# Serialising the per-block inverse stage of the paired triangular solve in phase B

A Trainium2 kernel in Tile, reviewed for correctness before it was run.

## The reference

~~~python
import math
import jax
import jax.numpy as jnp
from jax import lax
import numpy as np
D_MODEL = 1024
BATCH = 1
SEQ = 2048
DEPTH = 1
DEC_BATCH = 1
DEC_SEQ = 32
PAST_LEN = 1024
CHUNK = 64
BAND_CHUNKS = 8
ATT_WINDOW = BAND_CHUNKS * CHUNK
A_HEADS = 8
A_HEAD_DIM = D_MODEL // 16
A_WIDTH = A_HEADS * A_HEAD_DIM
REL_MAX = 128
N_REL = (CHUNK - 1) + REL_MAX + 1
B_HEADS = 8
B_HEAD_DIM = D_MODEL // 16
B_WIDTH = B_HEADS * B_HEAD_DIM
B_QKV = 3 * B_WIDTH
CONV_W = 4
GDN_CHUNK = 64
SPLIT_SIZES = (A_WIDTH, A_WIDTH, A_WIDTH, A_WIDTH, B_QKV, B_WIDTH, B_HEADS, B_HEADS, D_MODEL, D_MODEL)
IN_DIM = 4 * A_WIDTH + B_QKV + B_WIDTH + 2 * B_HEADS + 2 * D_MODEL
ALPHA = (2 * DEPTH) ** 0.25
BETA = (8 * DEPTH) ** -0.25
LN_EPS = 1e-5
NORM_EPS = 1e-6
kernel_name = 'hybrid_chunkband_gdn_streaming_step'
def layer_norm(x, g, b):
    xf = x.astype(jnp.float32)
    mu = jnp.mean(xf, axis=-1, keepdims=True)
    var = jnp.mean(jnp.square(xf - mu), axis=-1, keepdims=True)
    y = (xf - mu) * lax.rsqrt(var + LN_EPS) * g.astype(jnp.float32) + b.astype(jnp.float32)
    return y.astype(x.dtype)
def split_projection(p):
    cuts = np.cumsum(SPLIT_SIZES)[:-1].tolist()
    return jnp.split(p, cuts, axis=-1)
def l2_normalize(z):
    zf = z.astype(jnp.float32)
    return zf * lax.rsqrt(jnp.sum(zf * zf, axis=-1, keepdims=True) + NORM_EPS)
def band_attention(q, k, v, q_pos, k_pos, k_valid, rel_bias):
    s = jnp.einsum('bqhd,bkhd->bhqk', q, k).astype(jnp.float32) * (A_HEAD_DIM ** -0.5)
    rel = jnp.clip(q_pos[:, None] - k_pos[None, :], -(CHUNK - 1), REL_MAX) + (CHUNK - 1)
    s = s + rel_bias[:, rel].astype(jnp.float32)[None]
    s = jnp.where(k_valid[None, None, None, :], s, -1e30)
    p = jax.nn.softmax(s, axis=-1)
    return jnp.einsum('bhqk,bkhd->bqhd', p.astype(v.dtype), v)
def chunk_band_attention(q, k, v, rel_bias):
    bsz, t, h, d = q.shape
    n_chunks = t // CHUNK
    band = ATT_WINDOW + CHUNK
    pad = ((0, 0), (ATT_WINDOW, 0), (0, 0), (0, 0))
    kp = jnp.pad(k, pad)
    vp = jnp.pad(v, pad)
    q_blocks = jnp.moveaxis(q.reshape(bsz, n_chunks, CHUNK, h, d), 1, 0)
    k_offs = jnp.arange(band, dtype=jnp.int32)
    q_offs = jnp.arange(CHUNK, dtype=jnp.int32)
    def one_chunk(args):
        c, q_blk = args
        start = c * CHUNK
        k_blk = lax.dynamic_slice_in_dim(kp, start, band, axis=1)
        v_blk = lax.dynamic_slice_in_dim(vp, start, band, axis=1)
        k_pos = start - ATT_WINDOW + k_offs
        q_pos = start + q_offs
        return band_attention(q_blk, k_blk, v_blk, q_pos, k_pos, k_pos >= 0, rel_bias)
    o = lax.map(one_chunk, (jnp.arange(n_chunks, dtype=jnp.int32), q_blocks))
    return jnp.moveaxis(o, 0, 1).reshape(bsz, t, h, d)
def causal_conv(x_full, w, t):
    acc = x_full[:, 0:t] * w[0]
    for i in range(1, CONV_W):
        acc = acc + x_full[:, i:i + t] * w[i]
    return acc
def gated_delta_rule(q, k, v, g, beta, s0):
    f32 = jnp.float32
    bsz, t, h, dk = q.shape
    dv = v.shape[-1]
    blk = min(t, GDN_CHUNK)
    nb = t // blk
    def to_blocks(z):
        z = z.astype(f32).reshape((bsz, nb, blk, h) + z.shape[3:])
        return jnp.moveaxis(jnp.swapaxes(z, 2, 3), 1, 0)
    qb = to_blocks(q)
    kb = to_blocks(k)
    vb = to_blocks(v)
    gb = to_blocks(g)
    bb = to_blocks(beta)
    gc = jnp.cumsum(gb, axis=-1)
    causal = jnp.tril(jnp.ones((blk, blk), dtype=bool))
    strict = jnp.tril(jnp.ones((blk, blk), dtype=f32), -1)
    decay = jnp.exp(jnp.where(causal, gc[..., :, None] - gc[..., None, :], -jnp.inf))
    k_beta = kb * bb[..., None]
    v_beta = vb * bb[..., None]
    m = jnp.einsum('nbhid,nbhjd->nbhij', k_beta, kb) * decay * strict
    eye = jnp.eye(blk, dtype=f32)
    t_inv = lax.linalg.triangular_solve(eye + m, jnp.broadcast_to(eye, m.shape),
                                        left_side=True, lower=True, unit_diagonal=True)
    u = jnp.einsum('nbhij,nbhjd->nbhid', t_inv, v_beta)
    w = jnp.einsum('nbhij,nbhjd->nbhid', t_inv, k_beta * jnp.exp(gc)[..., None])
    qk = jnp.einsum('nbhid,nbhjd->nbhij', qb, kb) * decay
    def step(s, blk_in):
        q_c, k_c, u_c, w_c, gc_c, qk_c = blk_in
        v_new = u_c - jnp.einsum('bhld,bhde->bhle', w_c, s)
        o_c = (jnp.einsum('bhld,bhde->bhle', q_c * jnp.exp(gc_c)[..., None], s)
               + jnp.einsum('bhij,bhje->bhie', qk_c, v_new))
        g_last = gc_c[..., -1]
        k_dec = k_c * jnp.exp(g_last[..., None] - gc_c)[..., None]
        s = s * jnp.exp(g_last)[..., None, None] + jnp.einsum('bhld,bhle->bhde', k_dec, v_new)
        return s, o_c
    s_final, o = lax.scan(step, s0.astype(f32), (qb, kb, u, w, gc, qk))
    o = jnp.swapaxes(jnp.moveaxis(o, 0, 1), 2, 3).reshape(bsz, t, h, dv)
    return o, s_final
def trunk_layer(x, kv_past, conv_prev, s_prev, w_in, rel_bias, conv_w, a_log, dt_bias,
                gdn_norm_w, w_branch_a, w_branch_b, w_out, ln_g, ln_b):
    f32 = jnp.float32
    bsz, t, _ = x.shape
    qa, ka, va, za, qkv_b, zb, a_b, b_b, gate_a, gate_b = split_projection(x @ w_in)
    qa = qa.reshape(bsz, t, A_HEADS, A_HEAD_DIM)
    ka = ka.reshape(bsz, t, A_HEADS, A_HEAD_DIM)
    va = va.reshape(bsz, t, A_HEADS, A_HEAD_DIM)
    if kv_past is None:
        oa = chunk_band_attention(qa, ka, va, rel_bias)
        keep = min(ATT_WINDOW, t)
        new_k = ka[:, t - keep:]
        new_v = va[:, t - keep:]
    else:
        k_past, v_past = kv_past
        n_past = k_past.shape[1]
        k_all = jnp.concatenate([k_past.astype(ka.dtype), ka], axis=1)
        v_all = jnp.concatenate([v_past.astype(va.dtype), va], axis=1)
        q_pos = PAST_LEN + jnp.arange(t, dtype=jnp.int32)
        k_pos = PAST_LEN - n_past + jnp.arange(n_past + t, dtype=jnp.int32)
        oa = band_attention(qa, k_all, v_all, q_pos, k_pos, jnp.ones((n_past + t,), dtype=bool), rel_bias)
        new_k = ka
        new_v = va
    ya = (oa.reshape(bsz, t, A_WIDTH) * jax.nn.silu(za)) @ w_branch_a
    xp = jnp.concatenate([conv_prev.astype(qkv_b.dtype), qkv_b], axis=1)
    new_conv = xp[:, -(CONV_W - 1):]
    c = jax.nn.silu(causal_conv(xp, conv_w, t))
    qb, kb, vb = jnp.split(c, 3, axis=-1)
    qb = l2_normalize(qb.reshape(bsz, t, B_HEADS, B_HEAD_DIM)) * (B_HEAD_DIM ** -0.5)
    kb = l2_normalize(kb.reshape(bsz, t, B_HEADS, B_HEAD_DIM))
    vb = vb.reshape(bsz, t, B_HEADS, B_HEAD_DIM)
    g = -jnp.exp(a_log.astype(f32)) * jax.nn.softplus(a_b.astype(f32) + dt_bias.astype(f32))
    beta = jax.nn.sigmoid(b_b.astype(f32))
    ob, s_new = gated_delta_rule(qb, kb, vb, g, beta, s_prev)
    ob = ob * lax.rsqrt(jnp.mean(ob * ob, axis=-1, keepdims=True) + NORM_EPS) * gdn_norm_w.astype(f32)
    ob = ob.astype(x.dtype).reshape(bsz, t, B_WIDTH)
    yb = (ob * jax.nn.silu(zb)) @ w_branch_b
    mix = jax.nn.sigmoid(gate_a) * ya + jax.nn.sigmoid(gate_b) * yb
    y = layer_norm(ALPHA * x + mix @ w_out, ln_g, ln_b)
    return y, (new_k, new_v, new_conv, s_new.astype(x.dtype))
def setup_inputs(seed: int = 0) -> dict:
    key = jax.random.key(seed)
    ks = jax.random.split(key, 24)
    nrm = jax.random.normal
    n_cache = min(ATT_WINDOW, PAST_LEN)
    x_prompt = nrm(ks[0], (BATCH, SEQ, D_MODEL), jnp.float32)
    x_sample = nrm(ks[1], (DEC_BATCH, DEC_SEQ, D_MODEL), jnp.float32)
    cache_attn_k = nrm(ks[2], (DEPTH, DEC_BATCH, n_cache, A_HEADS, A_HEAD_DIM), jnp.float32)
    cache_attn_v = nrm(ks[3], (DEPTH, DEC_BATCH, n_cache, A_HEADS, A_HEAD_DIM), jnp.float32) * BETA
    state_conv = nrm(ks[4], (DEPTH, DEC_BATCH, CONV_W - 1, B_QKV), jnp.float32)
    state_gdn = nrm(ks[5], (DEPTH, DEC_BATCH, B_HEADS, B_HEAD_DIM, B_HEAD_DIM), jnp.float32) * 0.05
    ln0_g = 1.0 + 0.05 * nrm(ks[6], (D_MODEL,), jnp.float32)
    ln0_b = 0.02 * nrm(ks[7], (D_MODEL,), jnp.float32)
    col_scale = np.ones((IN_DIM,), np.float32)
    col_scale[2 * A_WIDTH:3 * A_WIDTH] = BETA
    v_off = 4 * A_WIDTH + 2 * B_WIDTH
    col_scale[v_off:v_off + B_WIDTH] = BETA
    w_in = nrm(ks[8], (DEPTH, D_MODEL, IN_DIM), jnp.float32) * (D_MODEL ** -0.5) * jnp.asarray(col_scale)
    rel_bias = 0.5 * nrm(ks[9], (DEPTH, A_HEADS, N_REL), jnp.float32)
    conv_w = nrm(ks[10], (DEPTH, CONV_W, B_QKV), jnp.float32) * (CONV_W ** -0.5)
    a_log = jnp.log(jax.random.uniform(ks[11], (DEPTH, B_HEADS), jnp.float32, 1.0, 16.0))
    dt = jnp.exp(jax.random.uniform(ks[12], (DEPTH, B_HEADS), jnp.float32, math.log(1e-3), math.log(1e-1)))
    dt_bias = dt + jnp.log(-jnp.expm1(-dt))
    gdn_norm_w = 1.0 + 0.05 * nrm(ks[13], (DEPTH, B_HEAD_DIM), jnp.float32)
    w_branch_a = nrm(ks[14], (DEPTH, A_WIDTH, D_MODEL), jnp.float32) * (A_WIDTH ** -0.5) * BETA
    w_branch_b = nrm(ks[15], (DEPTH, B_WIDTH, D_MODEL), jnp.float32) * (B_WIDTH ** -0.5) * BETA
    w_out = nrm(ks[16], (DEPTH, D_MODEL, D_MODEL), jnp.float32) * (D_MODEL ** -0.5) * BETA
    ln_g = 1.0 + 0.05 * nrm(ks[17], (DEPTH, D_MODEL), jnp.float32)
    ln_b = 0.02 * nrm(ks[18], (DEPTH, D_MODEL), jnp.float32)
    return {'x_prompt': x_prompt, 'x_sample': x_sample,
            'cache_attn_k': cache_attn_k, 'cache_attn_v': cache_attn_v,
            'state_conv': state_conv, 'state_gdn': state_gdn,
            'ln0_g': ln0_g, 'ln0_b': ln0_b, 'w_in': w_in, 'rel_bias': rel_bias,
            'conv_w': conv_w, 'a_log': a_log, 'dt_bias': dt_bias, 'gdn_norm_w': gdn_norm_w,
            'w_branch_a': w_branch_a, 'w_branch_b': w_branch_b, 'w_out': w_out,
            'ln_g': ln_g, 'ln_b': ln_b}
def reference(x_prompt, x_sample, cache_attn_k, cache_attn_v, state_conv, state_gdn,
              ln0_g, ln0_b, w_in, rel_bias, conv_w, a_log, dt_bias, gdn_norm_w,
              w_branch_a, w_branch_b, w_out, ln_g, ln_b):
    hp = layer_norm(x_prompt, ln0_g, ln0_b)
    hs = layer_norm(x_sample, ln0_g, ln0_b)
    n_prompt = x_prompt.shape[0]
    conv_zero = jnp.zeros((n_prompt, CONV_W - 1, B_QKV), x_prompt.dtype)
    s_zero = jnp.zeros((n_prompt, B_HEADS, B_HEAD_DIM, B_HEAD_DIM), jnp.float32)
    kp_list = []
    vp_list = []
    cp_list = []
    sp_list = []
    ks_list = []
    vs_list = []
    cs_list = []
    ss_list = []
    for l in range(DEPTH):
        params = (w_in[l], rel_bias[l], conv_w[l], a_log[l], dt_bias[l], gdn_norm_w[l],
                  w_branch_a[l], w_branch_b[l], w_out[l], ln_g[l], ln_b[l])
        hp, (k_p, v_p, c_p, s_p) = trunk_layer(hp, None, conv_zero, s_zero, *params)
        hs, (k_s, v_s, c_s, s_s) = trunk_layer(hs, (cache_attn_k[l], cache_attn_v[l]),
                                               state_conv[l], state_gdn[l], *params)
        kp_list.append(k_p)
        vp_list.append(v_p)
        cp_list.append(c_p)
        sp_list.append(s_p)
        ks_list.append(k_s)
        vs_list.append(v_s)
        cs_list.append(c_s)
        ss_list.append(s_s)
    return (hp, hs,
            jnp.stack(kp_list), jnp.stack(vp_list), jnp.stack(cp_list), jnp.stack(sp_list),
            jnp.stack(ks_list), jnp.stack(vs_list), jnp.stack(cs_list), jnp.stack(ss_list))
_drawn_inputs = setup_inputs
def setup_inputs(seed=0):
    import zlib
    import numpy as np
    out = dict(_drawn_inputs(seed))
    spreads = {}
    factors = {'cache_attn_k': 8.0,
     'cache_attn_v': 8.0,
     'rel_bias': 8.0,
     'gdn_norm_w': 8.0,
     'w_branch_a': 8.0,
     'ln_b': 2.909}
    for name, (base, spread) in spreads.items():
        noise = np.random.default_rng([zlib.crc32(name.encode()), seed]).standard_normal(out[name].shape)
        drawn = base * np.exp(spread * noise) if base else spread * noise
        out[name] = jnp.asarray(drawn.astype(out[name].dtype))
    for name, factor in factors.items():
        out[name] = (out[name] * factor).astype(out[name].dtype)
    return out
~~~

## The kernel before

This version deadlocked:

~~~text
DeadlockException: Deadlock detected!
Tile tu_2337 (needed by I-2338, InstDMACopy from kernel.py::220) is waiting for a slot of tag 'tu' (without tag= or offset=, a tile's tag is its name) of pool 'bp0' (bufs=1); all of that tag's slots are held by tu_2301.
If the tiles on a line above must be live at the same time, raise bufs= for their tag or give some of them another tag.
  line 2004, in kernel: with _tile.TileContext(nc) as tc:
~~~

Parts that the change does not touch are left out, as marked.

~~~python
import heapq
import math
from collections import deque
from contextlib import ExitStack
import concourse.bass as bass
import concourse.tile as tile
from concourse import mybir
from concourse._compat import with_exitstack
from concourse.masks import make_identity
F32 = mybir.dt.float32
F32R = mybir.dt.float32r
F16 = mybir.dt.float16
I32 = mybir.dt.int32
AF = mybir.ActivationFunctionType
ALU = mybir.AluOpType
AX = mybir.AxisListType
PSUM = bass.MemoryType.PSUM
DRAM = bass.MemoryType.DRAM
P = 128
D = 1024
KD = D // P
SEQ = 2048
DEC = 32
T = SEQ + DEC
HALF = SEQ // 2
NH = 8
NP = NH // 2
HD = 64
CH = 64
BAND = 512
KEYS = BAND + P
NREL = 192
GCOLS = SEQ + CH
ALPHA = 2.0 ** 0.25
LN_EPS = 1e-5
NORM_EPS = 1e-6
NEG = -1e30
NEVER = -1e37
PLN = 14.0 * math.log(2.0)
VTOP = 1024.0
SMALL = 2.0 ** -15
NQK = 4
NPAR, NSIDE = 4, 3
HEAD, TAIL = [2, 3], [6, 6]
AHEAD = 100.0
SPREAD = 20.0
HOP_PE, HOP, HOP_SAME = 0.1, 0.2, 0.12
FILL = [1, 1, 2, 1]
ORDER = [(0, 0), (0, 1), (0, 2), None]
# ... lines 50 to 52 left out
MARGIN = 1.6
LEAD = 5.0
BLOCKS = [
# ... lines 56 to 58 left out
FIRST = [
# ... lines 60 to 62 left out
AB_BLOCKS = [[(0, 512, 0), (512, 512, 0)], [(0, 512, 0), (512, 512, 0), (HALF, DEC, 0)]]
HCOLS = [HALF, HALF + DEC]
HS = (slice(0, HD), slice(HD, P))
# ... lines 66 to 207 left out
def trunk(ctx: ExitStack, tc: tile.TileContext, x_p, x_s, cache_k, cache_v, st_conv, st_gdn,
# ... lines 209 to 213 left out
    V = Engine(flow, nc.vector, "V")
    S = Engine(flow, nc.scalar, "S")
    G = Engine(flow, nc.gpsimd, "G")
    PE = Engine(flow, nc.tensor, "PE")
    nc.scalar.preload_act_table_set("exp_and_others")
    def dma(dst, src, eng=nc.sync):
# ... lines 220 to 225 left out
        return flow.transfer("SP" if eng is nc.sync else "S", n)
    def gate(n):
        return Gate(flow, n)
    def places(n):
# ... lines 230 to 232 left out
    const = ctx.enter_context(tc.tile_pool(name="const", bufs=1))
    psum = ctx.enter_context(tc.tile_pool(name="psum", bufs=1, space=PSUM))
    dram = ctx.enter_context(tc.tile_pool(name="dram", bufs=1, space=DRAM))
    banks = {"pj": 2, "b": 2}
    bank = {k: gate(n) for k, n in banks.items()}
    bank_pool = {k: psum for k in banks}
    def open_banks(stack, name, **more):
        pool = stack.enter_context(tc.tile_pool(name=name, bufs=1, space=PSUM, reuse_waits="tile"))
        for k, n in more.items():
            banks[k], bank[k], bank_pool[k] = n, gate(n), pool
    def pt(tag):
        return bank_pool[tag].tile([P, 512], F32, tag=tag, bufs=banks[tag], name=tag)
    g_dram = [dram.tile([NP, P, T], F32, name=f"g{b}") for b in range(2)]
    sig_dram = [[dram.tile([P, T], F32, name=f"sig{b}{f}") for f in range(KD)] for b in range(2)]
    z_dram = [dram.tile([P, SEQ], F32, name=f"z{p}") for p in range(NP)]
    gc_dram = dram.tile([NH, GCOLS], F32, name="gc_dram")
    ext_row = dram.tile([NH, 768], F32, name="ext_row")
    ext_dram = [dram.tile([P, 768], F32, name=f"ext_dram{h}") for h in range(NH)]
    kst_dram = [dram.tile([P, 2, BAND], F16, name=f"kst_d{p}") for p in range(NP)]
    v_dram = [dram.tile([P, BAND], F32, name=f"v_d{p}") for p in range(NP)]
    ident = const.tile([P, P], F32, name="ident")
    make_identity(nc, ident[:])
    ln0gT = const.tile([P, KD], F32, name="ln0gT")
    ln0bT = const.tile([P, KD], F32, name="ln0bT")
    cwT = const.tile([P, 12, 4], F32, name="cwT")
    gnw = const.tile([P, 1], F32, name="gnw")
    alog = const.tile([NH, 1], F32, name="alog")
    dtb = const.tile([NH, 1], F32, name="dtb")
    nalog = const.tile([NH, 1], F32, name="nalog")
    state = const.tile([P, NP, HD], F32, name="state")
    state_s = const.tile([P, NP, HD], F32, name="state_s")
    carry = const.tile([P, 12, 3], F32, name="carry")
    carry_s = const.tile([P, 12, 3], F32, name="carry_s")
    expo = const.tile([P, 2, 8], F32, name="expo")
    mhalf = const.tile([P, 8], F32, name="mhalf")
    one_c = const.tile([P, 1], F32, name="one_c")
    tiny = const.tile([P, P], F32, name="tiny")
    h_scale = const.tile([P, 4], F32, name="h_scale")
    w_sq = const.tile([P, 1], F32, name="w_sq")
    w_scale = const.tile([P, 49], F32, name="w_scale")
    w_inv = const.tile([P, 49], F32, name="w_inv")
    w_half = const.tile([P, 49], F32, name="w_half")
    sel = const.tile([P, 2], F32, name="sel")
    mv = const.tile([P, SEQ // P + 1, 2], F32, name="mv")
# ... lines 277 to 290 left out
    def norm_params(sp):
        prm0 = sp.tile([2 * KD, P], F32, name="prm0")
# ... lines 293 to 301 left out
        top = sp.tile([P, 2, KD], F32, name="top")
# ... lines 303 to 313 left out
    def setup(sp):
        prm = sp.tile([85, P], F32, name="prm")
# ... lines 316 to 345 left out
    def setup2(sp):
        rr = sp.tile([NH, NREL], F32, name="rr")
        yield dma(rr[:], rel_rev)
        ext = sp.tile([NH, 768], F32, name="ext")
# ... lines 350 to 359 left out
    hpool = ctx.enter_context(tc.tile_pool(name="hpool", bufs=1, side="right"))
    wpool = front.enter_context(tc.tile_pool(name="wpool", bufs=1, side="right"))
# ... lines 362 to 365 left out
    h_ready, l_ready = ([[mark() for _ in range(9)] for _ in range(2)] for _ in range(2))
    h_free = [gate(1), gate(1)]
    SPLIT = 512
    def build_h(half, xpool, nx):
        hT[half] = [None, None]
        ncols = HCOLS[half]
        nt = 4 - half
        x_gate, t_gate = gate(nx), gate(nt)
        freed, first = [mark(), mark()], mark()
        sizes = [SPLIT, ncols - SPLIT]
        tiles = [(n + P - 1) // P for n in sizes]
        def free(b):
            yield h_free[b]
            w = SPLIT if b == 0 else HALF + DEC - SPLIT
            hT[half][b] = [hpool.tile([P, KD, w], F16, tag=f"{x}{b}", name=f"{x}{half}{b}") for x in ("hi", "lo")]
            freed[b].done()
        def one(b, t, rows):
            c0 = t * P
            gt = half * 8 + b * 4 + t
            xt = xpool.tile([P, D], F32, tag="x", bufs=nx, name=f"x{gt}")
# ... lines 386 to 388 left out
            st = xpool.tile([P, 2, 6], F32, tag="st", bufs=nx, name=f"st{gt}")
# ... lines 390 to 403 left out
            def part(q):
# ... lines 405 to 417 left out
                tmp = xpool.tile([P, 4, P], F32, tag="tmp", bufs=nt, name=f"tmp{gt}{q}")
# ... lines 419 to 468 left out
    NRAW = 2
    raw_gate, w_gate, sig_slots = gate(NRAW), gate(2), gate(2)
    q_raw, q_w = Queue(flow), Queue(flow)
    def fetch(jobs):
        for job in jobs:
            yield raw_gate
            raw = wpool.tile([P, KD, P], F32, tag="wraw", bufs=NRAW, name="wraw")
# ... lines 476 to 484 left out
        for br, w in enumerate((w_a, w_b)):
            yield from claim_w(br)
            for k in range(NP):
                yield raw_gate
                wr = wpool.tile([P, KD, P], F32, tag="wraw", bufs=NRAW, name="wr")
# ... lines 490 to 498 left out
    def divide():
        while True:
            job, raw, t = yield from q_raw.get()
            yield w_gate
            hi = wpool.tile([P, KD, P], F16, tag="whi", bufs=2, name="whi")
            lo = wpool.tile([P, KD, P], F16, tag="wlo", bufs=2, name="wlo")
# ... lines 505 to 597 left out
    def claim_w(br):
# ... lines 599 to 605 left out
        ts = [pool.tile([P, NP, 512], F32R, tag=n, bufs=1, name=f"w{n}{br}") for n in names]
# ... lines 607 to 613 left out
    def carries():
        for src, dst in ((carry, nc_p), (carry_s, nc_s)):
            for q in range(3):
                yield sig_slots
                cr = wpool.tile([P, 512], F32, tag="sig", bufs=2, name="cr")
# ... lines 619 to 628 left out
    def job_gate(half, br, f):
        def evac(bi, c0, n, gcol, ps):
            yield sig_slots
            t = wpool.tile([P, 512], F32, tag="sig", bufs=2, name="sig")
# ... lines 633 to 640 left out
    def phase_b(half):
        stack = ExitStack()
        open_banks(stack, f"psb{half}", x=2, o=2)
        bp = stack.enter_context(tc.tile_pool(name=f"bp{half}", bufs=1, reuse_waits="tile"))
        last = half == 1
        nch_all = HALF // CH + last
        done = mark()
        def chunked(ap):
            return ap.rearrange("p (c i) -> p c i", i=CH)
        def hv(t, h):
            return t[h * HD:(h + 1) * HD]
        def bdv(t, h, nch):
            return t[h * HD:(h + 1) * HD, 0:nch, h * HD:(h + 1) * HD]
        def bcast(ap, nch):
            return ap.unsqueeze(2).to_broadcast([ap.shape[0], nch, HD])
        def diag(name, bufs):
            ts = []
            for i in range(bufs):
                t = bp.tile([P, 8, P], F32, name=f"{name}{i}")
                V.memset(t[:], 0.0)
                ts.append(t)
            return ts
        k_bd, qk_bd = (diag(n, NPAR) for n in ("k_bd", "qk_bd"))
        q_bd, kd_bd, u_bd = (diag(n, NSIDE) for n in ("q_bd", "kd_bd", "u_bd"))
        pd = [dram.tile([2, 32, 1024], F32, name=f"sol_p{half}{i}") for i in range(NP + last)]
        ud = [dram.tile([2, 32, 1024], F32, name=f"sol_u{half}{i}") for i in range(NP + last)]
        p_cs, v_ts = ([bp.tile([P, 8, HD], F32, name=f"{x}{i}") for i in range(NPAR)] for x in ("p_c", "v_t"))
        col = bp.tile([P, 2, NP, nch_all], F32, name="col")
        negc = bp.tile([P, NP, nch_all], F32, name="negc")
        decay_done = mark()
        class Block:
            pass
        def block(p, b):
            k = Block()
            k.p, k.b = p, b
            k.qk_ready, k.v_ready, k.z_ready, k.ready = mark(), mark(), mark(), mark()
            k.prep, k.side, k.out = mark(), mark(), mark()
            if p is None:
                k.nch = NP
                k.gcol, k.beta = col[:, 0, :, nch_all - 1], col[:, 1, :, nch_all - 1]
                k.negc = negc[:, :, nch_all - 1]
                k.state = [state_s[:, q, :] for q in range(NP)]
            else:
                cs = slice(8 * b, 8 * b + 8)
                k.nch = 8
                k.gcol, k.beta = col[:, 0, p, cs], col[:, 1, p, cs]
                k.negc = negc[:, p, cs]
                k.state = [state[:, p, :]] * 8
            return k
        blocks = [[block(p, b) for b in range(2)] for p in range(NP)]
        sample = block(None, 0) if last else None
        order = [k for pair in blocks for k in pair]
        if last:
            order.append(sample)
            sample.qk = bp.tile([P, 2, NP * CH], F32, name="qk_s")
            sample.v = bp.tile([P, NP * CH], F32, name="v_s")
            sample.z = bp.tile([P, NP, DEC], F32, name="z_s")
            G.memset(sample.qk[:], 0.0)
            G.memset(sample.v[:], 0.0)
        for n, k in enumerate(order):
            k.n = n
        raw_slots, qk_slots, v_slots = gate(2), gate(NQK), gate(2)
        par_slots, side_slots, u_slots, p_slots, vt_slots = (places(n) for n in (NPAR, NSIDE, NSIDE, NPAR, NPAR))
        e_slot, tail_slot = gate(1), gate(2)
        todo, decays, q_sys = Queue(flow), Queue(flow), Queue(flow)
        def job_ab():
            raw = raw_s = None
            def decay(bi, c0, n):
                w = max(n, CH)
                ab = raw[:, c0:c0 + w] if bi < 2 else raw_s[:, 0:w]
                t1 = bp.tile([P, 512], F32, tag="ex", bufs=1, name="row1")[0:NH]
                t2 = bp.tile([P, 8, HD], F32, tag="e_in", bufs=1, name="row2")[0:NH].rearrange("p c i -> p (c i)")
                yield tail_slot
                reset = bp.tile([P, 512], F32, tag="po", bufs=2, name="reset")[0:NH]
                G.memset(reset, 1.0)
                G.memset(chunked(reset)[:, :, 0:1], 0.0)
                if n < w:
                    V.memset(t2[:, n:w], 0.0)
                a = ab[0:NH, 0:n]
                be = ab[32:40, 0:n]
                V.tensor_scalar(out=be, in0=be, scalar1=0.5, scalar2=0.5, op0=ALU.mult, op1=ALU.add)
                V.scalar_tensor_tensor(out=t1[:, 0:n], in0=a, scalar=-1.0, in1=a, op0=ALU.mult, op1=ALU.min)
                yield
                S.activation(out=t1[:, 0:n], in_=t1[:, 0:n], func=AF.Exp)
                S.activation(out=t1[:, 0:n], in_=t1[:, 0:n], func=AF.Ln, bias=one_c[0:NH])
                yield
                V.scalar_tensor_tensor(out=t2[:, 0:n], in0=a, scalar=0.0, in1=t1[:, 0:n], op0=ALU.max, op1=ALU.add)
                V.tensor_scalar(out=t2[:, 0:n], in0=t2[:, 0:n], scalar1=nalog[:], scalar2=None, op0=ALU.mult)
                V.tensor_tensor_scan(out=ab[0:NH, 0:w], data0=reset[:, 0:w], data1=t2[:, 0:w], initial=0.0,
                                     op0=ALU.mult, op1=ALU.add)
                tail_slot.give()
                yield
                t = dma(gc_dram[:, half * HALF + c0:half * HALF + c0 + w], ab[0:NH, 0:w])
                nb, cb = w // CH, c0 // CH
                yield bank["b"]
                cps = pt("b")[:, 0:nb * 40].rearrange("p (c r) -> p c r", r=40)
                for c in range(nb):
                    for h in range(2):
                        PE.matmul(cps[HS[h], c, :], ab[0:40, c * CH:(c + 1) * CH], ident[0:40, 0:40],
                                  start=True, stop=True)
                yield
                for qn, r0 in ((0, 0), (1, 32)):
                    for h in range(2):
                        V.tensor_copy(col[HS[h], qn, :, cb:cb + nb],
                                      cps[HS[h], :, r0 + h:r0 + NH:2].rearrange("p c n -> p n c"))
                bank["b"].give()
                yield
                nv = negc[:, :, cb:cb + nb]
                S.activation(out=nv, in_=col[:, 0, :, cb:cb + nb], func=AF.Exp)
                V.tensor_scalar(out=nv, in0=nv, scalar1=-1.0, scalar2=None, op0=ALU.mult)
                if bi == len(AB_BLOCKS[half]) - 1:
                    yield t
                    decay_done.done()
            def evac(bi, c0, n, gcol, ps):
                nonlocal raw, raw_s
                if bi == 0:
                    raw = bp.tile([P, 2, 32, 32], F32, tag="sys_p", bufs=1, name="ab")[:, 0].rearrange("p j i -> p (j i)")
                    G.memset(raw[0:40, 0:HALF], 0.0)
                    if last:
                        raw_s = bp.tile([P, CH], F32, name="ab_s")
                        V.memset(raw_s[:], 0.0)
                ab = raw[:, c0:c0 + n] if bi < 2 else raw_s[:, 0:n]
                inv = w_inv[:, 48:49]
                S.activation(out=ab[0:40], in_=ps[HD:HD + 40, 0:n], func=AF.Copy, scale=inv[HD:HD + 40])
# ... lines 765 to 774 left out
        def conv(raw, f, n, out):
            acc = bp.tile([P, 512], F32, tag="acc", bufs=1, name="acc")
# ... lines 777 to 782 left out
            e = bp.tile([P, 512], F32, tag="e", bufs=1, name="e")
# ... lines 784 to 791 left out
        def job_conv(p, i):
            f = 4 * i + p
            raw = raw_s = None
            def begin():
                nonlocal raw, raw_s
                raw = bp.tile([P, 3 + HALF], F32, tag="raw", bufs=2, name=f"raw{p}{i}")
                G.tensor_copy(raw[:, 0:3], carry[:, f, :])
                if last:
                    raw_s = bp.tile([P, 3 + DEC], F32, tag="raw_s", bufs=2, name=f"raws{p}{i}")
                    G.tensor_copy(raw_s[:, 0:3], carry_s[:, f, :])
            def finish(b):
                k = blocks[p][b]
                if i == 0:
                    yield qk_slots
                    k.qk = bp.tile([P, 2, 512], F32, tag="qk", bufs=NQK, name=f"qk{p}{b}")
                if i == 2:
                    yield v_slots
                    k.v = bp.tile([P, 512], F32, tag="v", bufs=2, name=f"v{p}{b}")
# ... lines 810 to 836 left out
        def job_z(p):
            def evac(bi, c0, n, gcol, ps):
                m = min(n, HALF - c0)
                yield sig_slots
                t = wpool.tile([P, 512], F32, tag="sig", bufs=2, name="zb")
# ... lines 842 to 859 left out
        def prep():
            yield decay_done
            for k in order:
                yield e_slot
                nch = k.nch
                n = nch * CH
                gcb = k.gcb = bp.tile([P, 512], F32, tag="gcb", bufs=1, name="gcb")
# ... lines 867 to 875 left out
                e_in = k.e_in = bp.tile([P, 8, HD], F32, tag="e_in", bufs=1, name="e_in")
# ... lines 877 to 885 left out
                k.sc = bp.tile([P, 4, 8], F32, tag="sc", bufs=9, name="sc")
                s_k, s_l = (k.sc[:, i, 0:nch] for i in (2, 3))
                V.tensor_tensor(out=s_k, in0=chunked(gcb[:, 0:n])[:, :, CH - 1], in1=k.gcol, op=ALU.subtract)
                ex = k.ex = bp.tile([P, 512], F32, tag="ex", bufs=1, name="ex")
# ... lines 890 to 923 left out
        def side(k, ss):
# ... lines 925 to 929 left out
            for h in range(2):
                V.tensor_tensor(out=bdv(k.qb, h, nch), in0=chunked(hv(k.qk, h)[:, 0, 0:n]),
                                in1=chunked(hv(k.ex, h)[:, 0:n]), op=ALU.mult)
                yield
            e_slot.give()
            swap = bp.tile([P, 2, 8], F32, tag="low", bufs=3, name="swap")
            for h in range(2):
# ... lines 937 to 968 left out
        def system(k):
# ... lines 970 to 981 left out
            ss = bp.tile([P, 2, 8], F32, tag="ss", bufs=9, name="ss")
            k.rr = bp.tile([P, 8], F32, tag="rr", bufs=9, name="rr")
# ... lines 984 to 987 left out
            inv = bp.tile([P, 8], F32, tag="inv", bufs=2, name="inv")
# ... lines 989 to 1001 left out
                pv = ps[:, 0:(g1 - g0) * P].rearrange("p (c a d) -> p c a d", a=2, d=HD)
                V.tensor_tensor(out=p_c[:, g0:g1], in0=pv[:, :, 1, :], in1=e_p[:, g0:g1], op=ALU.mult)
                yield
                for h in range(2):
                    V.tensor_tensor(out=qkb[HS[h], g0:g1, HS[h]], in0=hv(pv, h)[:, :, 0, :],
                                    in1=hv(e_in, h)[:, g0:g1], op=ALU.mult)
                bank["b"].give()
                yield
            dv = pd[k.n // 2][k.n % 2].rearrange("(c k) (j i) -> k j c i", k=4, i=32)
            for q in range(4):
                b = q % 2
                t = dma(dv[q][:, 0:nch], p_c[q * 32:q * 32 + 32, 0:nch, b * 32:b * 32 + 32])
            q_sys.put((k, t))
            flow.start(side(k, ss))
        def solve():
            while True:
                k, t = yield from q_sys.get()
                some, ts = [k], [t]
                if k.p is not None:
                    k, t = yield from q_sys.get()
                    some.append(k)
                    ts.append(t)
                nb, n = len(some), k.n // 2
                sys_p = bp.tile([P, 2, 32, 32], F32, tag="sys_p", bufs=1, name="sys_p")[:, 0:nb]
                sys_u = bp.tile([P, 2, 8, 32], F32, tag="sys_u", bufs=1, name="sys_u")[:, 0:nb]
                sys_t = bp.tile([P, 160], F32, tag="sys_t", bufs=1, name="sys_t")[:, 0:nb * 80]
                sys_t = sys_t.rearrange("p (b n) -> p b n", b=nb)
                G.memset(sys_u, 0.0)
                for g in range(4):
                    for b in range(nb):
                        G.memset(sys_u[g * 32:(g + 1) * 32, b].rearrange("p r i -> p (r i)")[:, g::36], 1.0)
                p0 = pd[n][:]
                for b, t in enumerate(ts):
                    yield t
                    ts[b] = dma(sys_p[:, b].rearrange("p j i -> p (j i)"),
                                bass.AP(p0.tensor, p0.offset + b * 32768, [[0, 4], [1024, 32], [1, 1024]]))
                for t in ts:
                    yield t
                yield from substitute(nb, sys_p, sys_u, sys_t)
                for b, k in enumerate(some):
                    for g in range(4):
                        t = dma(ud[n][b].rearrange("s (r g i) -> g s r i", g=4, i=32)[g],
                                sys_u[g * 32:(g + 1) * 32, b])
                    flow.start(inverse(k, t))
        def substitute(nb, sys_p, sys_u, sys_t):
            for j in range(31):
                nr = j // 4 + 1
                w = 31 - j
                tv = sys_t[:, :, 0:nr * w].rearrange("p b (r w) -> p b r w", w=w)
                V.tensor_tensor(out=tv,
                                in0=sys_u[:, :, 0:nr, j:j + 1].to_broadcast([P, nb, nr, w]),
                                in1=sys_p[:, :, j:j + 1, j + 1:32].to_broadcast([P, nb, nr, w]), op=ALU.mult)
                V.tensor_tensor(out=sys_u[:, :, 0:nr, j + 1:32], in0=sys_u[:, :, 0:nr, j + 1:32],
                                in1=tv, op=ALU.subtract)
                yield
        def inverse(k, t):
            k.un = yield from u_slots.take()
            k.ub = u_bd[k.un]
            nch, ub, p_c = k.nch, k.ub, k.p_c
            u0 = ud[k.n // 2][:]
            yield t
            tu = bp.tile([P, 8, 32], F32, tag="tu", bufs=1, name="tu")
            t = dma(tu[:, 0:nch], bass.AP(u0.tensor, u0.offset + k.n % 2 * 32768, [[32, P], [4096, nch], [1, 32]]))
            yield t
            tu_t = bp.tile([P, 8, 32], F32, tag="tu_t", bufs=1, name="tu_t")
            V.transpose(out=tu_t[:, 0:nch], in_=tu[:, 0:nch])
            for h in range(2):
                for b in range(2):
                    r0 = h * HD + b * 32
                    S.copy(out=ub[r0:r0 + 32, 0:nch, r0:r0 + 32], in_=tu[r0:r0 + 32, 0:nch])
            yield
            z_c = bp.tile([P, 8, 32], F32, tag="z_c", bufs=1, name="z_c")
            yield bank["b"]
            ps = pt("b")
            for h in range(2):
                r0 = h * HD
                for c in range(nch):
                    PE.matmul(ps[r0 + 32:r0 + 64, c * 32:(c + 1) * 32], p_c[r0:r0 + 32, c, 32:64], tu_t[r0:r0 + 32, c, :],
                              start=True, stop=True)
            yield
            for h in range(2):
                r0 = h * HD + 32
                S.activation(out=z_c[r0:r0 + 32, 0:nch], func=AF.Copy, scale=-1.0,
                             in_=ps[r0:r0 + 32, 0:nch * 32].rearrange("p (c i) -> p c i", i=32))
            yield
            for h in range(2):
                r0 = h * HD + 32
                for c in range(nch):
                    PE.matmul(ps[r0 - 32:r0, 256 + c * 32:256 + (c + 1) * 32], z_c[r0:r0 + 32, c, :],
                              tu[r0:r0 + 32, c, :], start=True, stop=True)
            yield
            for h in range(2):
                r0 = h * HD
                S.copy(out=ub[r0:r0 + 32, 0:nch, r0 + 32:r0 + 64],
                       in_=ps[r0:r0 + 32, 256:256 + nch * 32].rearrange("p (c i) -> p c i", i=32))
            bank["b"].give()
            p_slots.back(k.pn)
            yield k.side
            k.ready.done()
        x_banks = places(2)
        xb, ob_ = ([pt(x) for _ in range(2)] for x in "xo")
        left = [len(order)]
        def outputs(m, x, os_, vc=None, end=None):
            PE.matmul(os_, m, x, start=vc is None, stop=vc is not None)
            yield
            if vc is not None:
                S.copy(out=vc, in_=os_)
                if end:
                    end.done()
        def chain(some):
            for k in some:
                yield k.ready
                xn = yield from x_banks.take()
                sc, v_t = k.sc, k.v_t
                xs, ys, ds_ = (xb[xn][:, i * HD:(i + 1) * HD] for i in range(3))
                os_ = ob_[xn][:, 0:HD]
                for c in range(k.nch):
                    st = k.state[c]
                    vc = v_t[:, c if k.p is None else c % 4 * 2 + c // 4, :]
                    PE.matmul(xs, k.kb[:, c, :], st, start=True, stop=True)
                    yield
                    r = bp.tile([P, HD], F32, tag=f"r{xn}", bufs=2, name="r")
                    V.scalar_tensor_tensor(out=r[:], in0=xs, scalar=k.negc[:, c:c + 1], in1=vc, op0=ALU.mult, op1=ALU.add)
                    yield
                    PE.matmul(ys, k.ub[:, c, :], r[:], start=True, stop=True)
                    flow.start(outputs(k.qb[:, c, :], st, os_))
                    yield
                    vn = bp.tile([P, HD], F32, tag=f"vn{xn}", bufs=2, name="vn")
                    V.tensor_scalar(out=vn[:], in0=ys, scalar1=sc[:, 1, c:c + 1], scalar2=None, op0=ALU.mult)
                    yield
                    PE.matmul(ds_, k.kdb[:, c, :], vn[:], start=True, stop=True)
                    flow.start(outputs(k.qkb[:, c, :], vn[:], os_, vc, k.out if c == k.nch - 1 else None))
                    V.scalar_tensor_tensor(out=st, in0=st, scalar=sc[:, 3, c:c + 1], in1=ds_, op0=ALU.mult, op1=ALU.add)
                    yield
                yield k.out
                x_banks.back(xn)
                par_slots.back(k.par)
                side_slots.back(k.sn)
                u_slots.back(k.un)
                flow.start(tail(k))
        def tail(k):
            nch = k.nch
            n = nch * CH
            yield tail_slot
            sq = bp.tile([P, 512], F32, tag="po", bufs=2, name="sqo")
            S.activation(out=chunked(sq[:, 0:n]), in_=k.v_t[:, 0:nch], func=AF.Square)
            yield
            ms = bp.tile([P, 3, 8], F32, tag="ms", bufs=2, name="ms")
            m0, m1, m2 = (ms[:, i, 0:nch] for i in range(3))
            V.tensor_reduce(out=m0, in_=chunked(sq[:, 0:n]), axis=AX.X, op=ALU.add)
            lens = k.rr[:, 0:nch]
            if k.p is not None:
                m1, lens = m1.rearrange("p (j a) -> p a j", a=2), lens.rearrange("p (a j) -> p a j", a=2)
            V.tensor_scalar(out=m1, in0=lens, scalar1=0.5 * HD ** -0.5, scalar2=None, op0=ALU.mult)
            m1 = ms[:, 1, 0:nch]
            yield
            V.tensor_tensor(out=m0, in0=m0, in1=m1, op=ALU.mult)
# ... lines 1159 to 1169 left out
            if k.p is None:
                gb = bp.tile([P, NP, DEC], F32, tag="gs", bufs=1, name="gs")
# ... lines 1172 to 1184 left out
            else:
                gb = bp.tile([P, 2, 4 * CH], F32, tag="po", bufs=2, name="gb")
# ... lines 1187 to 1194 left out
                gz = bp.tile([P, 1], F32, tag="gz", bufs=2, name="gz")
# ... lines 1196 to 1206 left out
            if k.p is None:
                yield
                for q in range(NP):
                    dma(g_dram[1][q][:, SEQ:T], gb[:, q, :])
            tail_slot.give()
            left[0] -= 1
            if not left[0]:
# ... lines 1214 to 1223 left out
    def phase_a(half):
        stack = ExitStack()
        open_banks(ctx if half else stack, f"psa{half}", a=3, c=1)
        ap = stack.enter_context(tc.tile_pool(name=f"ap{half}", bufs=1, reuse_waits="tile"))
        last = half == 1
        base = BAND if last else 0
        KW = base + HALF
        done = mark()
        vf_slot, vt_slots, kst_slots, q_slots, z_slots, turn_slot = gate(1), gate(2), gate(2), gate(2), gate(1), gate(1)
        ro_slots, bias_slots, vs_slot, sample_slot = gate(2), [gate(2), gate(1)], gate(2), gate(1)
        last_block = len(BLOCKS[half]) - 1
        part_slots = gate(3)
        def divide_rows(ps, m, leave):
            yield part_slots
            hi = ap.tile([P, 512], F16, tag="ph_", bufs=3, name="rhi")
            lo = ap.tile([P, 512], F16, tag="pl_", bufs=3, name="rlo")
# ... lines 1240 to 1248 left out
        for i in range(2):
            t = ap.tile([P, 2, HALF], F16, name=f"ql{i}")
# ... lines 1251 to 1261 left out
        def biases():
            for k in pairs:
                k.bias = []
                for h in range(2):
                    yield bias_slots[h]
                    b = ap.tile([P, KEYS], F32, tag=f"bias{h}", bufs=2 - h, name=f"bias{k.p}{h}")
# ... lines 1268 to 1276 left out
        def rows_out(src, n, dst, p):
            for t in range(0, n, P):
# ... lines 1279 to 1283 left out
                ro = ap.tile([P, P], F32, tag="ro", bufs=2, name="ro")
# ... lines 1285 to 1289 left out
        def job_v(k):
            p = k.p
            vf = vt = t0 = None
            def begin():
                nonlocal vf, vt, t0
                vf = ap.tile([P, KW + DEC], F32, tag="vf", bufs=1, name=f"vf{p}")
                k.vt = vt = ap.tile([P, KW // P, 2, P], F16, tag="vt", bufs=2, name=f"vt{p}")
                t0 = dma(vf[:, 0:BAND], v_dram[p][:]) if last else 0.0
            def rest():
                if not last:
                    dma(v_dram[p][:], vf[:, HALF - BAND:HALF])
                vmax = k.vmax = ap.tile([P, 1], F32, tag="vmax", bufs=2, name="vmax")
                vsc = ap.tile([P, 1], F32, tag="vsc", bufs=2, name="vsc")
# ... lines 1303 to 1307 left out
                for t in range(0, KW // P, 4):
                    yield turn_slot
                    vs = ap.tile([P, 512], F32, tag="vs", bufs=1, name="vs")
# ... lines 1311 to 1324 left out
                if last:
# ... lines 1326 to 1330 left out
                    k.v_s = ap.tile([DEC, P], F32, tag="v_s", bufs=2, name="v_s")
# ... lines 1332 to 1345 left out
        def job_k(k):
            p = k.p
            kst = t0 = None
            def begin():
                nonlocal kst, t0
                k.kst = kst = ap.tile([P, 2, KW], F16, tag="kst", bufs=2, name=f"kst{p}")
                k.k_s = ap.tile([P, DEC], F32, tag="k_s", bufs=2, name=f"ks{p}") if last else None
                t0 = dma(kst[:, :, 0:BAND], kst_dram[p][:]) if last else 0.0
            def evac(bi, c0, n, gcol, ps):
# ... lines 1355 to 1359 left out
                def leave():
                    nonlocal kr
                    if last and c0 + n > HALF - BAND:
                        yield vs_slot
                        kr = ap.tile([P, 272], F32, tag="kr", bufs=2, name="kr")
# ... lines 1365 to 1386 left out
        def job_q(k):
            p = k.p
            qd = ql = None
            def begin():
                nonlocal qd, ql
                u = k.unit = ap.tile([P, 4], F32, tag="unit", bufs=2, name=f"unit{p}")
# ... lines 1393 to 1399 left out
                k.qd = qd = ap.tile([P, 2, HALF], F16, tag="qd", bufs=2, name=f"qd{p}")
                k.ql = ql = low_q[p % 2]
                k.q_s = ap.tile([P, DEC], F32, tag="q_s", bufs=2, name=f"qs{p}") if last else None
# ... lines 1403 to 1424 left out
        def job_z(k):
            p = k.p
            zs = None
            def begin():
                nonlocal zs
                k.zs = zs = ap.tile([P, HCOLS[half]], F32, tag="zs", bufs=1, name=f"zs{p}")
            def evac(bi, c0, n, gcol, ps):
# ... lines 1432 to 1438 left out
                if bi == last_block:
                    yield k.v
                    k.gsc = ap.tile([P, 1], F32, tag="gsc", bufs=1, name="gsc")
# ... lines 1442 to 1444 left out
        class Tile:
            pass
        og_slots, sb_slots, q_val = gate(4), [gate(2), gate(2)], [Queue(flow), Queue(flow)]
        def scores(h):
            hr = HS[h]
            for k in pairs:
# ... lines 1451 to 1453 left out
                for t in range(8):
# ... lines 1455 to 1458 left out
                    if t not in k.tiles:
                        w = k.tiles[t] = Tile()
                        w.rs = ap.tile([P, 2], F32, tag="rs", bufs=6, name="rs")
# ... lines 1462 to 1466 left out
                    sb = ap.tile([P, KEYS], F32, tag=f"sb{h}", bufs=2, name="sb")
                    mx = ap.tile([P, 3], F32, tag=f"mx{h}", bufs=2, name="mx")
# ... lines 1469 to 1493 left out
        def values(h):
            hr = HS[h]
            while True:
                k, t, gt, w, sb, nk, kc = yield from q_val[h].get()
                ph = ap.tile([P, 5, P], F16, tag=f"ph{h}", bufs=1, name="ph")
                pl = ap.tile([P, 5, P], F16, tag=f"pl{h}", bufs=1, name="pl")
# ... lines 1500 to 1543 left out
        def store(k, t, gt, w):
            V.reciprocal(out=w.rs[:], in_=w.rs[:])
            yield
            ob = ap.tile([P, P], F32, tag="ob", bufs=2, name="ob")
# ... lines 1548 to 1554 left out
            ga = ap.tile([P, P], F32, tag="ga", bufs=2, name="ga")
# ... lines 1556 to 1567 left out
        def sample(k):
# ... lines 1569 to 1573 left out
            kc_t = ap.tile([P, 512], F32, tag="vs", bufs=1, name="kc_t")[:].rearrange("p (t q) -> p t q", q=P)
            vc_t = ap.tile([P, 4, P], F32, tag="vc_t", bufs=1, name="vc_t")
# ... lines 1576 to 1588 left out
            rs = ap.tile([P, 2], F32, tag="rs_s", bufs=1, name="rss")
            for h in range(2):
                hr = HS[h]
                sb = ap.tile([DEC, BAND + DEC], F32, tag="sb_s", bufs=1, name="sbs")
                mx = ap.tile([P, 3], F32, tag="mx_s", bufs=1, name="mxs")
# ... lines 1594 to 1615 left out
                pf = ap.tile([P, 5, DEC], F32, tag="pf", bufs=1, name="pf")
# ... lines 1617 to 1626 left out
            ob = ap.tile([DEC, P], F32, tag="ob_s", bufs=1, name="obs")
# ... lines 1628 to 1634 left out
            ga = ap.tile([P, DEC], F32, tag="ga_s", bufs=1, name="gas")
# ... lines 1636 to 1690 left out
    def last_weights():
        x_t = []
        for _ in range(3):
            yield x_slots
            x_t.append(fp.tile([P, D], F32, tag="xt", bufs=3, name="wr")[:])
# ... lines 1696 to 1731 left out
    FB = 256
    NB = SEQ // FB
    FW = FB + DEC
    all_done = mark()
    g_slot, m_slot, x_slots = gate(1), gate(1), gate(3)
    SGB = 3
    sg_slots = [gate(SGB), gate(SGB)]
    q_g, q_x, q_sg = [Queue(flow), Queue(flow)], [Queue(flow), Queue(flow)], Queue(flow)
    def split_g(ghi, glo, p, m, n, t):
# ... lines 1741 to 1747 left out
    def load_g():
        yield jobs_near
        for b in range(NB):
# ... lines 1751 to 1753 left out
            for br in range(2):
                ghi = gp.tile([P, NP, FW], F32R, tag=f"ghi{br}", bufs=1, name="ghi")
                glo = gp.tile([P, NP, FW], F32R, tag=f"glo{br}", bufs=1, name="glo")
# ... lines 1757 to 1767 left out
    def merge():
        yield jobs_done
        for b in range(NB):
# ... lines 1771 to 1775 left out
            def fold(f, parts, n=n, m_ready=m_ready):
                nonlocal mh, ml
                if f == 0:
                    yield fp_open
                    yield m_slot
                    mh = fp.tile([P, KD, FB], F32R, tag="mh", bufs=1, name="mh")
                    ml = fp.tile([P, KD, FB], F32R, tag="ml", bufs=1, name="ml")
# ... lines 1783 to 1857 left out
    def sg_ahead():
        yield jobs_near
        for b in range(NB):
            n = FB if b < NB - 1 else FW
            for f, br in order(b):
                yield sg_slots[br]
                sg = gp.tile([P, FW], F32, tag=f"sg{br}", bufs=SGB, name="sg")
# ... lines 1865 to 1877 left out
    def x_load(w, gt, rows):
        w.ready, w.half_done = mark(), mark()
        w.xt = xt = fp.tile([P, D], F32, tag="xt", bufs=3, name="xt")
        w.st = fp.tile([P, 2, 6], F32, tag="fst", bufs=3, name="fst")
# ... lines 1882 to 1891 left out
    def finish(w, gt, rows, c, ps, end):
# ... lines 1893 to 1907 left out
        m2 = fp.tile([P, 2], F32, tag="m2", bufs=2, name="m2")
# ... lines 1909 to 1924 left out
    with ExitStack() as stack0:
        open_banks(stack0, "ps0", a=3)
        xp = stack0.enter_context(tc.tile_pool(name="x0", bufs=1, reuse_waits="tile"))
# ... lines 1928 to 1936 left out
    for half in range(2):
# ... lines 1938 to 1941 left out
        if half:
            wr_pool.append(ctx.enter_context(tc.tile_pool(name="wr0", bufs=1)))
            wr_open.done()
            gp = ctx.enter_context(tc.tile_pool(name="gp", bufs=1, reuse_waits="tile"))
# ... lines 1946 to 1962 left out
    fp = ctx.enter_context(tc.tile_pool(name="fp", bufs=1, reuse_waits="tile"))
    wo = [[fp.tile([P, D], F32R, name=f"wo{x}{k}") for k in range(KD if x == "h" else KD - 2)] for x in "hl"]
# ... lines 1965 to 1967 left out
    fr = ctx.enter_context(tc.tile_pool(name="fr", bufs=1, side="right", reuse_waits="tile"))
    ms = fr.tile([P, KD, 2 * DEC], F32R, name="ms")
    wo[1] += [fr.tile([P, D], F32R, name=f"wol{k}") for k in range(KD - 2, KD)]
    rowv = {}
    for name in ("l0g", "l0b", "lng", "lnb"):
        rowv[name] = fr.tile([P, D], F32, name=name)
    flow.start(last_weights())
    flow.run(all_done)
def kernel(**inputs):
# ... lines 1977 to 2000 left out
    args = [nc.dram_tensor("in_" + k, v.shape, _mybir.dt.from_np(v.dtype), kind="ExternalInput").ap()
            for k, v in arrays.items()]
    args += [nc.dram_tensor("out_" + k, s, F32, kind="ExternalOutput").ap() for k, s in outs]
# ... lines 2004 to 2010 left out
~~~

## The change

The solve stage now handles two blocks of a head pair in one substitution pass and then starts one `inverse` coroutine per block. The inverse uses three single-buffered work tiles (`tu`, `tu_t`, `z_c`), and the build stopped because two inverses wanted `tu` at once. The change adds a one-place gate, `inv_slot`, which an inverse takes before it loads `tu` and gives back after its last copy out of PSUM. Only one inverse is then in flight over these tiles, with no extra SBUF.

~~~diff
--- before.py
+++ after.py
@@ -700,9 +700,9 @@
         for n, k in enumerate(order):
             k.n = n
         raw_slots, qk_slots, v_slots = gate(2), gate(NQK), gate(2)
         par_slots, side_slots, u_slots, p_slots, vt_slots = (places(n) for n in (NPAR, NSIDE, NSIDE, NPAR, NPAR))
-        e_slot, tail_slot = gate(1), gate(2)
+        e_slot, inv_slot, tail_slot = gate(1), gate(1), gate(2)
         todo, decays, q_sys = Queue(flow), Queue(flow), Queue(flow)
         def job_ab():
             raw = raw_s = None
             def decay(bi, c0, n):
@@ -1058,8 +1058,9 @@
             k.un = yield from u_slots.take()
             k.ub = u_bd[k.un]
             nch, ub, p_c = k.nch, k.ub, k.p_c
             u0 = ud[k.n // 2][:]
+            yield inv_slot
             yield t
             tu = bp.tile([P, 8, 32], F32, tag="tu", bufs=1, name="tu")
             t = dma(tu[:, 0:nch], bass.AP(u0.tensor, u0.offset + k.n % 2 * 32768, [[32, P], [4096, nch], [1, 32]]))
             yield t
@@ -1094,8 +1095,9 @@
                 r0 = h * HD
                 S.copy(out=ub[r0:r0 + 32, 0:nch, r0 + 32:r0 + 64],
                        in_=ps[r0:r0 + 32, 256:256 + nch * 32].rearrange("p (c i) -> p c i", i=32))
             bank["b"].give()
+            inv_slot.give()
             p_slots.back(k.pn)
             yield k.side
             k.ready.done()
         x_banks = places(2)
~~~

## The check

The check is the build for the chip, then a run in the instruction-level simulator with its race detector on. The run must end, and the outputs must be finite and agree with the reference within bounds. The ways it can end:

A. it passes
B. a data race: two accesses to the same memory (SBUF, PSUM or DRAM) that nothing orders, a PSUM bank conflict among them
C. a semaphore race: a wait that different increments can meet, or an increment or clear that is not ordered with a wait and can change what the wait sees
D. deadlock or hang: instructions wait on each other for ever, whether the build finds the cycle, the simulator stops, or the run times out
E. NaN or inf turns up in an output or on the way
F. wrong values: finite, but they differ from the reference by more than the check allows
G. a read of memory that was never written or still holds another tile's data, or an access out of bounds
H. the build refuses the kernel: no space, an operand or instruction that the hardware rules do not allow, or a check of the builder such as low-precision accumulation
I. the chip stops the program with an error

## The review, before the run

**Slots of `tu`, `tu_t`, `z_c` (the reported deadlock).** `solve` runs `flow.start(inverse(k, t))` twice for a pair. In the old order the second block's `tu` load was emitted before the first block's reads of `tu`, with one slot. Now `yield inv_slot` precedes the `tu` load.

The accesses of `tu` are the DMA, `V.transpose`, the `S.copy` of the diagonal blocks and the second `PE.matmul`. `tu_t` is last read by the first matmul, `z_c` by the second. All are emitted before `inv_slot.give()`. Emission order is therefore a legal order for all three tags.

**Counts on the gate.** There is one take and one give per inverse with no branch between, over 8 blocks in half 0 and 9 in half 1. The gate is made inside `phase_b`, so each half has its own.

**Hold and wait.** `u_slots.take()` comes before `inv_slot`, so a holder of `inv_slot` never waits for a u place. It waits only for a transfer and for `bank["b"]`. The visible holders of that bank (`decay`, `system`) do not need `inv_slot`. `p_slots.back` and `yield k.side` come after the give, so a slow `side` cannot pin the gate.

**Order of the pair.** `solve` uses `k.n // 2` of the second block and indexes by position. `prep` takes `e_slot` (one place), and `side(k)` gives it back only after `q_sys.put` for that block. Systems therefore arrive in `order`, the sample last and alone. With three side places, block 2 gets the third, so block 3's system can still run. The previous version also ran the whole flow to the exit of the TileContext.

**Other single-buffer tiles.** `sys_p`, `sys_u` and `sys_t` belong to one sequential `solve`, and the DMAs out of `sys_u` are emitted before the next trip. `ab` shares tag `sys_p`, but `prep` waits on `decay_done`. In `tail`, two `po` slots serve `sqo` then `gb`; `sqo` is last read before `gb`, so two tails hold at most two.

**Layouts.**
- System index is c*4+q, row j, column i. Both `pd` and `ud` are [2,32,1024], and the offset 32768 per block is right.
- Ones at `g::36` fall on row r, column 4r+g, for 8 rows.
- `nr = j // 4 + 1` covers every nonzero row.
- The temporary peaks at 4*19=76 for j=12, under 80.
- `[[32, P], [4096, nch], [1, 32]]` reads back four systems of 32 rows per chunk.
- The off-diagonal block comes out as -U11 P12 U22, written to the partitions and columns `ub` needs.

**PSUM.** Each matmul in the inverse is start and stop alone, so nothing accumulates. The first products use columns 0–255, the second 256–511, in different quadrants. Tile orders the bank's readers and writers.

**DRAM ordering.** The hand-made APs keep `p0.tensor` and `u0.tensor`, so dependencies should follow the DRAM tile. The value `t` from the last of four DMAs serves only the emission model.

**Least trusted place.** The sample block has `nch` = 4, so `system` writes only systems 0–15 of `pd[4][0]`. The solve loads `[[0, 4], [1024, 32], [1, 1024]]`, all 32 systems. Unless an omitted line fills the rest, 16 partitions of each group carry NaN through `substitute` and into `ud`.

The inverse reads only chunks 0–3, which are systems 0–15, and partitions do not mix in the elementwise VectorE instructions of `substitute`. Nothing of this reaches an output. It is harmful only if the simulator objects to NaN on the way.

A second doubt is that the shifted emission order might expose another tag later in the program, since the earlier build stopped early. The visible tags give no case.

**Numerics.** The gate changes only order. The substitution stays in fp32.

Chances: A 0.58, B 0.04, C 0.01, D 0.15, E 0.09, F 0.04, G 0.05, H 0.03, I 0.01.

Forecast: A

## The result

The version produced NaN or inf.

~~~text
NonfiniteError: sol_p14_10044 has 65536 nan elements, 50%
~~~

## The repair

A later version passed the same check. Against the failing version:

~~~diff
--- before.py
+++ after.py
@@ -656,20 +656,20 @@
         def diag(name, bufs):
             ts = []
             for i in range(bufs):
                 t = bp.tile([P, 8, P], F32, name=f"{name}{i}")
                 V.memset(t[:], 0.0)
                 ts.append(t)
             return ts
         k_bd, qk_bd = (diag(n, NPAR) for n in ("k_bd", "qk_bd"))
         q_bd, kd_bd, u_bd = (diag(n, NSIDE) for n in ("q_bd", "kd_bd", "u_bd"))
-        pd = [dram.tile([2, 32, 1024], F32, name=f"sol_p{half}{i}") for i in range(NP + last)]
-        ud = [dram.tile([2, 32, 1024], F32, name=f"sol_u{half}{i}") for i in range(NP + last)]
+        pd = [dram.tile([2, 32, 1024], F32, name=f"sol_p{half}{i}") for i in range(NP)]
+        ud = [dram.tile([2, 32, 1024], F32, name=f"sol_u{half}{i}") for i in range(NP)]
         p_cs, v_ts = ([bp.tile([P, 8, HD], F32, name=f"{x}{i}") for i in range(NPAR)] for x in ("p_c", "v_t"))
         col = bp.tile([P, 2, NP, nch_all], F32, name="col")
         negc = bp.tile([P, NP, nch_all], F32, name="negc")
         decay_done = mark()
         class Block:
             pass
         def block(p, b):
             k = Block()
             k.p, k.b = p, b
@@ -1001,33 +1001,33 @@
                     yield
                 pv = ps[:, 0:(g1 - g0) * P].rearrange("p (c a d) -> p c a d", a=2, d=HD)
                 V.tensor_tensor(out=p_c[:, g0:g1], in0=pv[:, :, 1, :], in1=e_p[:, g0:g1], op=ALU.mult)
                 yield
                 for h in range(2):
                     V.tensor_tensor(out=qkb[HS[h], g0:g1, HS[h]], in0=hv(pv, h)[:, :, 0, :],
                                     in1=hv(e_in, h)[:, g0:g1], op=ALU.mult)
                 bank["b"].give()
                 yield
-            dv = pd[k.n // 2][k.n % 2].rearrange("(c k) (j i) -> k j c i", k=4, i=32)
+            dv = pd[k.n // 2 % NP][k.n % 2].rearrange("(c k) (j i) -> k j c i", k=4, i=32)
             for q in range(4):
                 b = q % 2
                 t = dma(dv[q][:, 0:nch], p_c[q * 32:q * 32 + 32, 0:nch, b * 32:b * 32 + 32])
             q_sys.put((k, t))
             flow.start(side(k, ss))
         def solve():
             while True:
                 k, t = yield from q_sys.get()
                 some, ts = [k], [t]
                 if k.p is not None:
                     k, t = yield from q_sys.get()
                     some.append(k)
                     ts.append(t)
-                nb, n = len(some), k.n // 2
+                nb, n = len(some), k.n // 2 % NP
                 sys_p = bp.tile([P, 2, 32, 32], F32, tag="sys_p", bufs=1, name="sys_p")[:, 0:nb]
                 sys_u = bp.tile([P, 2, 8, 32], F32, tag="sys_u", bufs=1, name="sys_u")[:, 0:nb]
                 sys_t = bp.tile([P, 160], F32, tag="sys_t", bufs=1, name="sys_t")[:, 0:nb * 80]
                 sys_t = sys_t.rearrange("p (b n) -> p b n", b=nb)
                 G.memset(sys_u, 0.0)
                 for g in range(4):
                     for b in range(nb):
                         G.memset(sys_u[g * 32:(g + 1) * 32, b].rearrange("p r i -> p (r i)")[:, g::36], 1.0)
                 p0 = pd[n][:]
@@ -1052,19 +1052,19 @@
                                 in0=sys_u[:, :, 0:nr, j:j + 1].to_broadcast([P, nb, nr, w]),
                                 in1=sys_p[:, :, j:j + 1, j + 1:32].to_broadcast([P, nb, nr, w]), op=ALU.mult)
                 V.tensor_tensor(out=sys_u[:, :, 0:nr, j + 1:32], in0=sys_u[:, :, 0:nr, j + 1:32],
                                 in1=tv, op=ALU.subtract)
                 yield
         def inverse(k, t):
             k.un = yield from u_slots.take()
             k.ub = u_bd[k.un]
             nch, ub, p_c = k.nch, k.ub, k.p_c
-            u0 = ud[k.n // 2][:]
+            u0 = ud[k.n // 2 % NP][:]
             yield inv_slot
             yield t
             tu = bp.tile([P, 8, 32], F32, tag="tu", bufs=1, name="tu")
             t = dma(tu[:, 0:nch], bass.AP(u0.tensor, u0.offset + k.n % 2 * 32768, [[32, P], [4096, nch], [1, 32]]))
             yield t
             tu_t = bp.tile([P, 8, 32], F32, tag="tu_t", bufs=1, name="tu_t")
             V.transpose(out=tu_t[:, 0:nch], in_=tu[:, 0:nch])
             for h in range(2):
                 for b in range(2):
~~~

## Which parts matter

Each of these was run through the same check:

- the repair without its part at lines 665 to 666 (from `pd = [dram.tile([2, 32, 1024], F32, name=f"sol_p{half}{i}") for i in r`) of the failing version: passed the check
- only the part of the repair at lines 665 to 666 (from `pd = [dram.tile([2, 32, 1024], F32, name=f"sol_p{half}{i}") for i in r`) of the failing version: was refused by the build ("IndexError: list index out of range /   line 1942, in trunk: flow.run(done) /   line 135, in run: what = next(s.gen)")
- only the part of the repair at lines 1024 to 1024 (from `nb, n = len(some), k.n // 2`) of the failing version: produced NaN or inf ("NonfiniteError: sol_u14_10049 has 16384 nan elements, 100%")
- the repair without its part at lines 1010 to 1010 (from `dv = pd[k.n // 2][k.n % 2].rearrange("(c k) (j i) -> k j c i", k=4, i=`) of the failing version: was refused by the build ("IndexError: list index out of range /   line 1942, in trunk: flow.run(done) /   line 135, in run: what = next(s.gen)")
- the repair without its part at lines 1024 to 1024 (from `nb, n = len(some), k.n // 2`) of the failing version: was refused by the build ("IndexError: list index out of range /   line 2007, in kernel: trunk(tc, *args) /   line 1942, in trunk: flow.run(done)")
- the repair without its part at lines 1061 to 1061 (from `u0 = ud[k.n // 2][:]`) of the failing version: was refused by the build ("IndexError: list index out of range /   line 2007, in kernel: trunk(tc, *args) /   line 1942, in trunk: flow.run(done)")

## Why

**The fault.** In half 1 the sample block is the ninth block, so `k.n` is 8 and `k.n // 2` is 4. It has a DRAM tile of its own, `pd[4]`, named `sol_p14` by `name=f"sol_p{half}{i}"`. No other block uses that tile.

`system` stores the block with `dv[q][:, 0:nch]`, where system index is c*4+q. The sample has `k.nch = NP`, which is 4. It therefore writes 4*4 = 16 whole systems of 1024 elements. Systems 16 to 31 of `pd[4][0]` are never written, and the simulator fills unwritten memory with NaN.

`solve` takes the sample alone (`if k.p is not None` fails), so `nb` is 1. Its load does not depend on `nch`:

`bass.AP(p0.tensor, p0.offset + b * 32768, [[0, 4], [1024, 32], [1, 1024]])`

This access covers 4*32*1024 = 131072 elements. The unwritten part is 4*16*1024 = 65536 of them, exactly half. That matches `sol_p14_10044 has 65536 nan elements, 50%`. The load is what the check stopped on, before the substitution.

The other blocks have `nch` = 8 and fill all 32 systems. Half 0 has no sample. Of the loads in `solve`, only the sample's reads unwritten systems.

**The gate.** `inv_slot` orders the inverses and touches neither `pd` nor its load. The defect was already in the earlier version, whose build ended in the deadlock over `tu`. With the gate the build got through and the simulator reached this load.

**What removes it.** Three lines of the repair act together. Each applies `% NP`: the store through `dv`, the index `n` in `solve`, and `u0` in `inverse`. The sample then uses index 8 // 2 % 4 = 0. Block 0 of the same half has already filled `pd[0][0]` completely. The sample overwrites systems 0 to 15, and 16 to 31 hold block 0's old finite values.

- Lines 665 to 666 only drop the spare tiles. The repair without them passed, so they have no part in the cure.
- Those lines alone gave an IndexError, because index 4 no longer exists in a list of four. The three runs that left out one `% NP` line gave the same error, because they kept the shortened lists.
- Line 1024 alone moved the error to `sol_u14_10049 has 16384 nan elements, 100%`. `solve` then loaded finite data from `pd[0]` and stored into `ud[0]`, while `inverse` still read `ud[4]`, which nobody wrote. Its access is 128*4*32 = 16384 elements. This run also confirms that the load in `solve` was the source of the first message.

With the larger lists kept, leaving out only the `dv` line should make `solve` use block 0's systems for the sample, giving finite wrong values. That is not run.

**Cure or silence.** The repair makes every byte of the load defined. It does not narrow the load. The sample pass still solves 16 stale systems whose results nobody uses: `inverse` reads `[4096, nch]` with `nch` = 4, which is systems 0 to 15. The useful arithmetic is the same before and after. It relies on block 0 having gone through the same tiles first, which `order` arranges.

**Not settled.** No run shows the failing version's outputs with the NaN check off.

## On a chip

By the code no harm would come of it: the undefined systems occupy partitions of their own in `sys_p` and `sys_u`, and `inverse` never reads their results. The Trainium skill's page "VectorE: DVE Perf Modes" says the partition lanes are independent with no path between them, so garbage there cannot spread in the elementwise instructions of `substitute`. Only the checker objects; no chip run is shown.

## The review in hindsight

The review found the right place and the right size: `nch` of 4, systems 0 to 15 written, all 32 loaded. It then forecast A and gave E only 0.09.

The step that went wrong is the weight given after "Nothing of this reaches an output. It is harmful only if the simulator objects to NaN on the way." The dataflow claim agrees with the printed code, but it answers another question. Case E covers NaN "in an output or on the way", and memory never written is filled with NaN. With no printed line filling the hole, the remaining condition should have carried most of the weight.

The hedge "Unless an omitted line fills the rest" could not be closed from the printed code. The printed code still offered only one writer of `pd`, the `dv[q][:, 0:nch]` store, in a tile used by one block. The element count 4*16*1024 out of 4*32*1024 could have been worked out before any run.

The review also expected the NaN to travel through `substitute` and into `ud`. The check stopped at the load. Its account of the gate fits the result: the build no longer deadlocked.

## What to carry to other kernels

When a short last block shares code with full blocks, compare the extent of each store with the extent of the load that reads it back. Here one followed `nch` and the other was fixed at 32 systems. That the extra values are unused does not help under a check that rejects NaN on the way. A change that removes a deadlock can let later code run for the first time, so that code needs the same review as the changed lines.
